# A change to a kernel

A Trainium2 kernel in Tile. Each change is traced through the code before it is run; then its result is given, and at the end why.

## The inputs

From the reference program:

~~~python
D_MODEL = 1024
BATCH = 1
SEQ = 1024
DEPTH = 1
DEC_BATCH = 8
DEC_SEQ = 8
PAST_LEN = 8192
PAGE_SIZE = 128
N_META = 16
H_A = 4
DV_A = D_MODEL // H_A
DK_A = DV_A // 2
CHUNK_A = 64
N_B = 64
H_B = D_MODEL // N_B
D_B = H_B * N_B
LORA_W = 64
LORA_A = 64
LORA_G = 128
D_FF = 2816
CONV_W = 3
LN_EPS = 1e-5
GN_EPS_B = 64e-5
ALPHA = (2 * DEPTH) ** 0.25
BETA = (8 * DEPTH) ** -0.25
P_A = 2 * H_A * DK_A + 2 * H_A * DV_A + 2 * H_A
P_B = 3 * D_B + LORA_W + LORA_A + LORA_G
OFF_B = 2 * D_MODEL + P_A
P_TOTAL = OFF_B + P_B
kernel_name = "hybrid_mlstm_rwkv7_gated_merge_convffn_step"
~~~

The reference program's inputs, by name, type and shape:

~~~text
x_prompt: float32 [1, 1024, 1024]
x_sample: float32 [8, 8, 1024]
state_mlstm_C: float32 [1, 8, 4, 128, 256]
state_mlstm_n: float32 [1, 8, 4, 128]
state_mlstm_m: float32 [1, 8, 4]
state_rwkv_S: float32 [1, 8, 16, 64, 64]
state_rwkv_shift: float32 [1, 8, 1024]
state_ffn_conv: float32 [1, 8, 2, 2816]
meta_tokens: float32 [16, 1024]
ln_in_g: float32 [1024]
ln_in_b: float32 [1024]
w_in: float32 [1, 1024, 8456]
b_if: float32 [1, 8]
mlstm_norm_g: float32 [1, 1024]
rwkv_mu: float32 [1, 3328]
rwkv_w0: float32 [1, 1024]
rwkv_w2: float32 [1, 64, 1024]
rwkv_a0: float32 [1, 1024]
rwkv_a2: float32 [1, 64, 1024]
rwkv_g2: float32 [1, 128, 1024]
rwkv_kk_scale: float32 [1, 1024]
rwkv_ka_scale: float32 [1, 1024]
rwkv_rk: float32 [1, 1024]
rwkv_lnx_g: float32 [1, 1024]
rwkv_lnx_b: float32 [1, 1024]
w_out: float32 [1, 1024, 1024]
ln1_g: float32 [1, 1024]
ln1_b: float32 [1, 1024]
ffn_w_up: float32 [1, 1024, 5632]
ffn_conv_w: float32 [1, 3, 2816]
ffn_conv_b: float32 [1, 2816]
ffn_w_down: float32 [1, 2816, 1024]
ln2_g: float32 [1, 1024]
ln2_b: float32 [1, 1024]
~~~

## The kernel

This version passes the check below. Parts that the changes do not touch are left out, as marked.

~~~python
import math
from contextlib import ExitStack
import concourse.bass as bass
import concourse.tile as tile
from concourse import mybir
from concourse._compat import with_exitstack
F32 = mybir.dt.float32
F32R = mybir.dt.float32r
AF = mybir.ActivationFunctionType
ALU = mybir.AluOpType
AX = mybir.AxisListType
P = 128
# ... lines 13 to 20 left out
NPASS = 3
W = 384
NP = 3
XCS = (346, 384, 384)
# ... lines 25 to 36 left out
class Trunk:
    def __init__(self, ctx, tc, i, o, cfg):
        self.lo_eng = tc.nc.vector
        self.ctx, self.tc, self.nc, self.i, self.o, self.cfg = ctx, tc, tc.nc, i, o, cfg
    def const(self, name, rows=slice(0, P)):
# ... lines 42 to 52 left out
    def split(self, src, width, w):
        nc = self.nc
        out = []
        for u in range(0, width, 512):
# ... lines 57 to 61 left out
            out.append((hi, lo))
# ... lines 63 to 71 left out
    def dense_fm(self, w, X, groups):
        for c0, n in groups:
            ps = self.psd.tile([P, 512], F32, name="d")
            for k in range(KT):
                self.mm3(ps[:, :n], w[k], (X[0][:, k, c0:c0 + n], X[1][:, k, c0:c0 + n]), k == 0, k == KT - 1)
            yield ps, c0, n
    def layer_norm(self, x, pool, g, b, n=P, eng=None):
        nc = self.nc
        r = slice(0, n)
        st = pool.tile([P, 2, 6], F32, name="lnst", bufs=2)
# ... lines 82 to 90 left out
        nc.scalar.activation(x, x, AF.Identity, bias=nm[r])
# ... lines 92 to 130 left out
    def setup_m(self, pool):
# ... lines 132 to 141 left out
        m0 = pool.tile([4, 8], F32, name="m0")
        nc.sync.dma_start(out=m0, in_=i["m0"])
        self.m0 = m0
# ... lines 145 to 164 left out
        lm = pool.tile([P, 4], F32, name="lm")
        nc.sync.dma_start(out=lm[:, 0:2], in_=i["lora_mu"])
        ts(lm[:, 2:4], lm[:, 0:2], -1.0, 1.0, op0=ALU.mult, op1=ALU.add)
        self.lm = lm
        self.carry = pool.tile([P, 26], F32, name="carry")
        self.mo = pool.tile([P, 2, 512], F32, name="S2")
        self.Xh = pool.tile([P, KT, W], F32R, name="Xh")
        self.Xl = pool.tile([P, KT, W], F32R, name="Xl")
        self.zz = pool.tile([P, KT, 2], F32, name="zz")
        nc.gpsimd.memset(self.zz, 0.0)
    def normalise(self, t):
        nc = self.nc
        x = self.xin.pop(t) if t in self.xin else self.load_x(t)
        self.layer_norm(x, self.mp, self.lng, self.lnb, P, self.nc.vector if t < self.cfg.get("tx", 1) else None)
        nc.sync.dma_start(out=self.xs_d[t], in_=x)
        if t == 0:
            nc.sync.dma_start(out=self.o["shift_s"], in_=x[7:64:8, :])
        if t == 8:
            nc.sync.dma_start(out=self.o["shift_p"], in_=x[127:128, :])
        return x
# ... lines 185 to 191 stand in the diff
        Xh, Xl = self.X[pas]
        def bank():
            return self.gh() if pas == 0 else self.psd.tile([P, 512], F32, name="d")
        def put(ps, dst):
            nc.scalar.copy(dst(Xh), ps)
            nc.vector.tensor_tensor(dst(Xl), ps, dst(Xh).bitcast(F32), op=ALU.subtract)
        if pas == 0:
            ps = bank()
            for k in range(KT):
                nc.tensor.transpose(ps[:, k * 8:k * 8 + 8], self.sh[0:8, k * 128:k * 128 + 128], ident[0:8, 0:8])
            put(ps[:, 0:64].rearrange("p (k q) -> p k q", q=8), lambda X: X[:, :, 0:72:9])
            z = self.zz
            nc.scalar.copy(Xh[:, :, 72:74], z)
            nc.scalar.copy(Xl[:, :, 72:74], z)
        for t in range(3 * pas, 3 * pas + 3):
            x = self.normed.pop(t) if t in self.normed else self.normalise(t)
            for kk in range(0, KT, 4):
                xv = x[:, kk * 128:kk * 128 + 512]
                ps = bank()
                for k in range(4):
# ... lines 212 to 218 left out
                else:
                    c0 = 90 + 128 * (t - 1) if pas == 0 else 128 * (t - 3 * pas)
                    put(pv, lambda X: X[:, kk:kk + 4, c0:c0 + 128])
                yield
        n, g0 = XCS[pas], XG0[pas]
        for X, d in zip((Xh, Xl), self.x_d):
            nc.sync.dma_start(out=d[:, :, g0:g0 + n], in_=X[:, :, 0:n].bitcast(F32))
    def reload_x(self, pas):
        n, g0 = XCS[pas], XG0[pas]
        for k in range(KT):
            for X, d in zip((self.Xh, self.Xl), self.x_d):
                self.nc.sync.dma_start(out=X[:, k, 0:n].bitcast(F32), in_=d[:, k, g0:g0 + n])
    def pieces(self, pas, ps, c0, n, dst):
        if pas:
            return [(ps[:, 0:n], dst[:, c0:c0 + n])]
        return [(ps[:, 0:72].rearrange("p (q t) -> p q t", q=8)[:, :, 1:9],
                 dst[:, 0:64].rearrange("p (q t) -> p q t", q=8)),
                (ps[:, 74:n], dst[:, 112:112 + n - 74])]
    def pieces4(self, pas, ps, c0, n, dst, m):
        out = []
        if pas == 0:
            out += [(ps[:, 0:72].rearrange("p (q t) -> p q t", q=8)[:, :, 1:9],
                     dst[:, 0, m, :].rearrange("p (q t) -> p q t", q=8)),
                    (ps[:, 74:90], dst[:, 0, 1 - m, 48:64])]
        m0 = 90 if pas == 0 else 0
        n0 = 1 if pas == 0 else 0
        v = ps[:, m0:n].rearrange("p (n e t) -> p n e t", e=2, t=64)
        return out + [(v[:, :, e, :], dst[:, n0:NP, e ^ m, :]) for e in range(2)]
    def lerp(self, pas, w, blk, mu, omu, dst, pool, m=0):
# ... lines 248 to 250 left out
        four = len(dst.shape) == 4
        pieces = (lambda a: self.pieces4(pas, a, 0, n, dst, m)) if four else (lambda a: self.pieces(pas, a, 0, n, dst))
        if pas == 0:
            nc.gpsimd.memset(dst[:, 0, 1 - m, 0:48] if four else dst[:, 64:112], 0.0)
        else:
            nc.gpsimd.tensor_scalar(sm[:, 0:1], self.carry[:, blk:blk + 1], 1.0, None, op0=ALU.mult)
        ps = self.psd.tile([P, 512], F32, name="d")
# ... lines 258 to 261 left out
        nc.scalar.activation(sm[:, 1:1 + n], ps[:, :n], AF.Copy, scale=mu)
        for (a, d), (b, _) in zip(pieces(ps), pieces(sm[:, 0:n])):
            nc.vector.scalar_tensor_tensor(d, a, omu, b, op0=ALU.mult, op1=ALU.add)
        if pas < NPASS - 1:
            nc.gpsimd.tensor_scalar(self.carry[:, blk:blk + 1], sm[:, n:n + 1], 1.0, None, op0=ALU.mult)
        yield
    def tanh_gate(self, pas, w, dst):
        nc = self.nc
        if pas == 0:
            nc.gpsimd.memset(dst[:, 64:112], 0.0)
        n = XCS[pas]
        ps = self.psd.tile([P, 512], F32, name="d")
# ... lines 274 to 277 left out
        for a, d in self.pieces(pas, ps, 0, n, dst):
            nc.scalar.activation(d, a, AF.Tanh, scale=0.5)
# ... lines 280 to 283 left out
    def lora(self, pas, w, pool):
        x = self.rs.tile([P, W], F32, name="sq")
        yield from self.lerp(pas, w, 24, self.lm[:, 0:1], self.lm[:, 2:3], x, pool)
        self.nc.scalar.activation(x[0:64], x[0:64], AF.Tanh)
        self.xwa = [self.rs.tile([P, W], F32R, name=n) for n in ("xw2", "xa2")]
        for m, (a, b) in zip(self.xwa, ((slice(0, 64), slice(64, 128)), (slice(64, 128), slice(0, 64)))):
            self.nc.scalar.copy(m[a], x[a])
            self.nc.vector.tensor_tensor(m[b], x[a], m[a].bitcast(F32), op=ALU.subtract)
    def lora_g(self, pas, w, pool):
# ... lines 293 to 295 left out
        nc.scalar.activation(x, x, AF.Tanh, scale=0.5)
# ... lines 297 to 299 left out
    def mlstm_gates(self, pas, pool):
# ... lines 301 to 308 left out
        for c0, n in self.groups[pas]:
            ps = self.psd.tile([P, 512], F32, name="d")
            for k in range(KT):
                self.mm3(ps[0:36, :n], (wh[:, k * 36:(k + 1) * 36], wl[:, k * 36:(k + 1) * 36]),
                         (Xh[:, k, c0:c0 + n], Xl[:, k, c0:c0 + n]), k == 0, k == KT - 1)
            nc.scalar.activation(li[:, c0:c0 + n], ps[0:4, :n], AF.Identity, bias=self.bif[0:4, :])
            nc.scalar.activation(fx[:, c0:c0 + n], ps[32:36, :n], AF.Identity, bias=self.bif[32:36, :])
        s = slice(0, XC)
        nc.scalar.activation(ax[:, s], fx[:, s], AF.Abs)
        nc.scalar.activation(ax[:, s], ax[:, s], AF.Exp, scale=-1.0)
        nc.scalar.activation(ax[:, s], ax[:, s], AF.Ln, bias=1.0)
# ... lines 320 to 325 left out
        if pas == 0:
            nc.vector.tensor_scalar(li[:, 0:72:9], self.m0, 1.0, None, op0=ALU.mult)
# ... lines 328 to 330 left out
            scan(b[:, 0:90], self.const("bmask", slice(0, 4)), lf[:, 0:90], 0.0, op0=ALU.mult, op1=ALU.add)
            nc.vector.memset(lf[:, 0:72:9], NEG)
            nc.vector.memset(lf[:, 72:74], NEG)
        for t in range(NM):
            c = slice(main0 + 128 * t, main0 + 128 * t + 128)
# ... lines 336 to 343 left out
        if pas < NPASS - 1:
# ... lines 345 to 358 left out
        mn = slice(main0, main0 + 128 * NM)
# ... lines 360 to 372 left out
        for t in range(NT):
            c0, n = self.tcols(pas, t)
            ps = self.gh()
            nc.tensor.transpose(ps[0:n, 0:128], RW[:, c0:c0 + n], self.const("ident"))
# ... lines 377 to 380 left out
        ps = self.gh()
        sel = self.const("sel", slice(32, 36)).rearrange("p (h c) -> p h c", h=4)
# ... lines 383 to 393 left out
    def mlstm_qkv(self, pas, h, pool, parts):
# ... lines 395 to 403 left out
        for n, (gs, ts) in enumerate(parts):
            first = len(parts) > 1
            def qk():
                for dst, nm, sc in ((q, "wq", 1.0), (k, "wk", 128 ** -0.5)):
                    w[nm] = w.get(nm) or self.wblock(i[nm][h])
                    for ps, c0, m in self.dense_fm(w[nm], X, [self.groups[pas][g] for g in gs]):
                        nc.scalar.mul(dst[:, c0:c0 + m], ps[:, :m], sc)
            if not first:
                qk()
            if wv is None:
# ... lines 414 to 416 left out
                for kq in range(4):
# ... lines 418 to 420 left out
                    ks = slice(kq * 2, kq * 2 + 2)
                    nc.scalar.copy(vh[:, ks], rv)
                    self.lo_eng.tensor_tensor(vl[:, ks], rv, vh[:, ks].bitcast(F32), op=ALU.subtract)
            for t in ts:
                c0, m = self.tcols(pas, t)
                ps = self.psd.tile([P, 512], F32, name="d")
                for kt in range(KT):
                    self.mm3(ps[0:m, 0:256], (X[0][:, kt, c0:c0 + m], X[1][:, kt, c0:c0 + m]),
# ... lines 429 to 433 left out
    def mlstm_head(self, pas, h, pool):
# ... lines 435 to 447 left out
        sel = self.const("sel", slice(0, 4)).rearrange("p (h c) -> p h c", h=4)
        for t in range(NT):
            c0, n = self.tcols(pas, t)
            cs = slice(c0, c0 + n)
# ... lines 452 to 457 left out
            mask = self.const("tri0", slice(0, 90)) if first else self.const("tri")
# ... lines 459 to 471 left out
            nc.scalar.activation(it[0:n, 0:257], pi[0:n, 0:257], AF.Copy, scale=CT[0:n, t, 1, h:h + 1])
# ... lines 473 to 475 left out
            if first:
                wm = pool.tile([P, 9], F32, name="wm")
                nc.vector.tensor_scalar(wm[0:n, :], self.const("rm9", slice(0, n)), CT[0:n, t, 3, h:h + 1], None, op0=ALU.mult)
# ... lines 479 to 490 left out
            else:
                tm = t - 1 if pas == 0 else t
                kw = pool.tile([P, 128], F32, name="kw", bufs=2)
                nc.scalar.activation(kw, pk[:, 0:128], AF.Copy, scale=CT[:, t, 3, h:h + 1])
# ... lines 495 to 498 left out
        if pas == NPASS - 1:
# ... lines 500 to 517 left out
        for cb in range(2):
            j = 2 * h + cb
            mo = self.mo[:, cb] if pas == NPASS - 1 and h == 3 else pool.tile([P, W], F32, name="mo", bufs=2)
# ... lines 521 to 533 left out
    def gate_o(self, pas, j, w, pool):
        th = self.tho[pas, j] = pool.tile([P, W], F32, name="tho", bufs=3)
        yield from self.tanh_gate(pas, w, th)
    def gate_a(self, pas, j, w, pool):
        nc = self.nc
        off = W * pas
        mA = pool.tile([P, W], F32, name="tho", bufs=3)
        nc.sync.dma_start(out=mA, in_=self.mA_d[j, :, off:off + W])
        th = pool.tile([P, W], F32, name="tho", bufs=3)
        yield from self.tanh_gate(pas, w, th)
        for t in (self.tho.pop((pas, j)), th):
            nc.vector.scalar_tensor_tensor(mA, t, 1.0, mA, op0=ALU.add, op1=ALU.mult)
        nc.sync.dma_start(out=self.gA_d[j, :, off:off + W], in_=mA)
    def gates_b(self, pas, j, w, pool):
# ... lines 548 to 554 left out
        th = pool.tile([P, W], F32, name="tho", bufs=3)
        yield from self.tanh_gate(pas, w, th)
        xg = self.xg
        def piece():
# ... lines 559 to 562 left out
        self.small += [(self.cfg.get("b1", 4), piece)]
# ... lines 564 to 578 left out
    def kr(e, m):
        s = 64 * (e ^ m)
        return slice(s, s + 64)
    def rwkv_k(self, pas, j, w, pool):
        nc, i = self.nc, self.i
        m = j % 2
        st = self.st[pas, j] = {}
        RA = pool.tile([P, NP, 4, 64], F32, name="RA", bufs=6)
        KB = pool.tile([P, NP, 4, 64], F32, name="KB", bufs=6)
        one, two = slice(0, 4, 3), slice(1, 3)
        rs, bs = (two, one) if m else (one, two)
        st.update(RA=RA, KB=KB, r=RA[:, :, rs, :], k=KB[:, :, rs, :], a=RA[:, :, bs, :], b=KB[:, :, bs, :])
        raw = self.wpool.tile([P, 512], F32, name="raw", bufs=3)[:, 0:256]
        nc.sync.dma_start(out=raw, in_=i["lora2"][j, :, 0:256])
        lw = [self.rs.tile([P, n], F32R, name=f"lw{n}", bufs=2) for n in (256, 128)]
        nc.scalar.copy(lw[0], raw)
        for q in (0, 64):
            a, c = slice(q, q + 64), slice(2 * q, 2 * q + 128)
            nc.gpsimd.tensor_tensor(lw[1][a], raw[a, c], lw[0][a, c].bitcast(F32), op=ALU.subtract)
        yield from self.lerp(pas, w, 8 + j, self.pt[:, j, 1:2], self.pd[:, j, 1:2], st["k"], pool)
        st["lw"] = lw
    def rwkv_r(self, pas, j, w, pool):
        nc = self.nc
        m = j % 2
        pt, pd, r_ = self.pt, self.pd, self.r
        mu = lambda n: pt[:, j, n:n + 1]
        dv = lambda n: pd[:, j, n:n + 1]
        tt, stt, ts = nc.vector.tensor_tensor, nc.vector.scalar_tensor_tensor, nc.vector.tensor_scalar
        act = nc.scalar.activation
        st = self.st[pas, j]
        r, k, a, b, lw = (st[n] for n in ("r", "k", "a", "b", "lw"))
# ... lines 610 to 621 stand in the diff
        sc = self.const("scan")
        nc.vector.tensor_tensor_scan(cw, sc[:, 64 * (pas > 0):64 * (pas > 0) + W], cw, 0.0, op0=ALU.mult, op1=ALU.add)
        act(Dt, cw, AF.Exp)
        act(cw, cw, AF.Exp, scale=-1.0)
        Di = cw
        pv = lambda x: x.rearrange("p (n e t) -> p n e t", e=2, t=64)
        sq = self.rs.tile([P, W], F32, name="sq")
        Dv, tv, sv = (pv(x) for x in (Dt, ta, sq))
        for e in range(2):
            act(sv[:, :, 1 - (e ^ m), :], k[:, :, e, :], AF.Square, scale=mu(5))
        nk = dv(5)
        for e in range(2):
            q = 1 if pas == 0 and e == 0 else 0
            stt(a[:, q:, e, 1:64], k[:, q:, e, 1:64], nk, Dv[:, q:, e, 0:63], op0=ALU.mult, op1=ALU.mult)
        ts(a[:, :, :, 0], k[:, :, :, 0], nk, None, op0=ALU.mult)
        if pas == 0:
            a0, k0, d0 = (x.rearrange("p (q t) -> p q t", q=8) for x in (a[:, 0, 0, :], k[:, 0, 0, :], Dt[:, 0:64]))
            stt(a0[:, :, 1:8], k0[:, :, 1:8], nk, d0[:, :, 0:7], op0=ALU.mult, op1=ALU.mult)
            ts(a0[:, :, 0], k0[:, :, 0], nk, None, op0=ALU.mult)
        yield from units
        n2 = r_["n2"]
        ps = self.psc.tile([P, 512], F32, name="y", bufs=2)
        for p in range(NP):
            self.mm(ps[:, 2 * p:2 * p + 2], sq[:, p * 128:(p + 1) * 128], self.const("bones2"))
        c = slice(6 * m, 6 * m + 6)
# ... lines 647 to 658 left out
        nc.gpsimd.tensor_scalar(gg, ta, dv(7), dv(8), op0=ALU.mult, op1=ALU.add)
        pts = ts if (pas, j) == (0, 0) else nc.gpsimd.tensor_scalar
        pts(ta, ta, 1.0, dv(6), op0=ALU.add, op1=ALU.mult)
# ... lines 662 to 665 left out
        if m:
            self.un[pas, j // 2] = dict(n2L=n2L)
        yield
    def pairs(self, pas, u):
        return [(m, self.st[pas, 2 * u + m]) for m in range(2)]
    def rwkv_g(self, pas, u, pool):
        nc = self.nc
        tt = nc.vector.tensor_tensor
        un = self.un[pas, u]
        A21 = un["A21"] = pool.tile([P, 12, 32], F32, name="A21", bufs=2)
        Gd = self.r["Gd"][:, 0:384].rearrange("p (t c) -> p t c", c=12)
        done, total = 0, 5 if pas == 0 else 4
        for m, st in self.pairs(pas, u):
# ... lines 679 to 681 left out
            for e in range(2):
                kr, br = self.kr(e, m), self.kr(1 - e, m)
                rc, ac = kr.start, br.start
                for p0, p1, smp in [(0, 1, 1), (1, NP, 0)] if pas == 0 and e == 0 else [(0, NP, 0)]:
                    mi = self.const("minc_s" if smp else "minc")
                    ms = self.const("mstr_s" if smp else "mstr")
                    n = p1 - p0
                    G = self.gbank().rearrange("p h (c x) -> p h c x", x=128)
                    for p in range(p0, p1):
                        for h in range(2):
                            hr = slice(64 * h, 64 * h + 64)
                            self.mm(G[:, h, p - p0, :], KB[hr, p, 2 * e:2 * e + 2, :], RA[hr, p, 2 * e:2 * e + 2, :])
                    def all_(rows, mask, cols, x):
                        return mask[rows, cols].unsqueeze(1).unsqueeze(1).broadcast_to([x, 2, n, cols.stop - cols.start])
                    hc = lambda t, rows: t[rows].rearrange("p (h c) x -> p h c x", h=2)[:, :, p0:p1, :]
                    for f in range(2):
                        q = slice(br.start + 32 * f, br.start + 32 * f + 32)
                        o = Gd[q, :, 6 * m:6 * m + 6].rearrange("p t (h c) -> p h c t", h=2)[:, :, p0:p1, :]
                        tt(o, G[q, :, 0:n, ac + 32 * f:ac + 32 * f + 32], all_(q, ms, slice(32 * f, 32 * f + 32), 32), op=ALU.mult)
                    q = slice(br.start, br.start + 32)
                    o = hc(A21[:, 6 * m:6 * m + 6], q)
                    if smp:
                        tt(o, G[q, :, 0:n, ac + 32:ac + 64], all_(q, ms, slice(32, 64), 32), op=ALU.mult)
                    else:
                        nc.scalar.copy(o, G[q, :, 0:n, ac + 32:ac + 64])
                    every = slice(0, P)
# ... lines 708 to 714 stand in the diff
        m = j % 2
        yield from self.lerp(pas, w, 16 + j, self.pt[:, j, 2:3], self.pd[:, j, 2:3], v4 if m else v, pool, m)
    def rwkv_t(self, pas, u, pool):
        nc = self.nc
        tt = nc.vector.tensor_tensor
        n2L, LX = self.un[pas, u]["n2L"], self.r["LX"]
        g = self.r["Gd"][:, 0:384]
        nc.vector.transpose(LX, bass.AP(g.tensor, g.offset, [list(g.ap[0]), [12, 32], [1, 32]]))
        tt(LX, LX, n2L.unsqueeze(2).broadcast_to([P, 32, 32]), op=ALU.mult)
        nc.gpsimd.memset(LX.rearrange("p t s -> p (t s)")[:, 0:1024:33], 1.0)
        for s in range(1, 31):
            m = 31 - s
            tm = pool.tile([P, 240], F32, name="tm")
            tv_ = tm[:, 0:m * s].rearrange("p (t s) -> p t s", s=s)
            tt(tv_, LX[:, s + 1:, s:s + 1].broadcast_to([P, m, s]),
# ... lines 730 to 738 stand in the diff
        st = self.st[pas, j]
        v = st["v"]
        bon = self.rb.tile([P, W], F32, name="bon", bufs=4)
        pv = lambda x: x.rearrange("p (n e t) -> p n e t", e=2, t=64)
        nc.gpsimd.tensor_tensor(pv(bon), st["r"], st["k"], op=ALU.mult)
        hi, lo = (pool.tile([P, W], F32R, name=n) for n in ("cw", "Dt"))
        rk = self.pt[:, j, 7:8]
        nc.scalar.mul(hi, bon, rk)
        nc.vector.scalar_tensor_tensor(lo, bon, rk, hi.bitcast(F32), op0=ALU.mult, op1=ALU.subtract)
        def piece():
            ps = self.psc.tile([P, 512], F32, name="y", bufs=2)
            for x in (hi, lo):
                self.mm(ps[:, :W], self.ones, x, x is hi, x is lo)
            if m:
                for e in range(2):
                    nc.vector.tensor_tensor(pv(bon)[:, :, e], pv(ps[:, :W])[:, :, e], pv(v)[:, :, 1 - e], op=ALU.mult)
# ... lines 755 to 761 stand in the diff
        un = self.un[pas, u]
# ... lines 763 to 769 stand in the diff
        Tn = pool.tile([P, 32, 32], F32, name="T1", bufs=2)
        nc.vector.transpose(Tn, LX.rearrange("p t s -> p s t"))
        yield m0 + 0.1
        P1 = A21
# ... lines 774 to 787 stand in the diff
        nc.scalar.copy(TT[:, 1, :, cs], Tx[:, :, cs])
        yield m0 + 0.15
        yield from (m0 + 0.17 for _ in product(P1, Tx, 32, 0, lambda w, h0: nc.scalar.copy(
            TT[h0, 1, :, cs].rearrange("p t c -> p c t"), w[h0])))
        if pas == 0:
            yield m0 + 0.2
            for m, st in self.pairs(pas, u):
                j = 2 * u + m
                S0 = pool.tile([P, 32, 32], F32, name="S0", bufs=2).rearrange("p a b -> p (a b)")
                S0 = S0.rearrange("p (s q x) -> p s q x", s=2, x=64)
                nc.gpsimd.memset(S0[0:64, 1], 0.0)
                nc.gpsimd.memset(S0[64:128, 0], 0.0)
                RAm = pool.tile([P, 32, 32], F32, name="T1", bufs=2).rearrange("p a b -> p (a b)")
                nc.gpsimd.memset(RAm, 0.0)
                nc.sync.dma_start(out=S0[0:64, 0], in_=i["S0"][j, 0:64])
                nc.sync.dma_start(out=S0[64:128, 1], in_=i["S0"][j, 64:128])
                for sl in range(2):
                    nc.gpsimd.tensor_scalar(
                        bass.AP(RAm.tensor, RAm.offset + 64 * sl, [list(RAm.ap[0]), [136, 8], [1, 8]]),
                        st["RA"][:, 0, sl, :].rearrange("p (q t) -> p q t", q=8), 1.0, None, op0=ALU.mult)
                st["smp"] = S0, RAm.rearrange("p (q s t) -> p q s t", s=2, t=64)
        yield 9
    def rwkv_chain(self, pas, u, pool):
        nc = self.nc
        tt, stt, ts = nc.vector.tensor_tensor, nc.vector.scalar_tensor_tensor, nc.vector.tensor_scalar
        ident = self.const("ident")
        un = self.un[pas, u]
        TT = un["TT"]
        prs = self.pairs(pas, u)
# ... lines 817 to 823 stand in the diff
            nc.tensor.transpose(pw[:, 0, :], st["v"][:, p * 128:(p + 1) * 128], ident)
            for n in range(2):
                nc.tensor.transpose(pw[:, 1 + n, :], st["KB"][:, p, 2 * n:2 * n + 2, :].rearrange("p a b -> p (a b)"), ident)
            VU = pool.tile([P, 2, 128], F32, name="VU", bufs=4)
            KBT = pool.tile([P, 2, 128], F32, name="KBT", bufs=4)
            for e in range(2):
                kr = self.kr(e, m)
# ... lines 831 to 838 stand in the diff
                krs, brs = ([self.kr(x, m) for m in range(2)] for x in (e, 1 - e))
                smp = pas == 0 and p == 0 and e == 0
                meta = pas == 0 and p == 0 and e == 1
                ch = 2 * p + e
                SD = []
                if not (smp or meta):
                    for m, st in prs:
                        sd = pool.tile([P, 128], F32, name="SD", bufs=4)
                        nc.gpsimd.tensor_scalar(sd, S2[m], st["DL"][:, ch:ch + 1], None, op0=ALU.mult)
                        SD.append(sd)
                yr = self.psc.tile([P, 512], F32, name="y", bufs=2)
                yy, rr = yr[:, 0:128], yr[:, 128:256]
                for w in range(2):
                    for m, st in prs:
                        at = (e ^ m) ^ w
                        rows, o = (brs[m], rr) if w else (krs[m], yy)
                        if smp:
                            S0, RAm = st["smp"]
                            for b in range(8):
                                self.mm(o[rows], RAm[:, b, at, :], S0[:, :, b, :], b == 0 and w == 0, False, True)
                        elif not meta:
                            self.mm(o[rows], st["RA"][:, p, 2 * e + at, :], S2[m], w == 0, False, True)
                for h in range(2):
                    for m, st in prs:
                        self.mm(rr[brs[m], hh[h]], st["Gk"][krs[m], h * NP + p, :], now[m][0][krs[m], e, hh[h]],
                                meta, meta or h == 1, True)
                Rs = pool.tile([P, 128], F32, name="Rs", bufs=2)
                nc.scalar.copy(Rs, rr)
                yield
                up = self.psc.tile([P, 512], F32, name="u")
                for h in range(2):
                    for m in range(2):
                        self.mm(up[brs[m], hh[h]], TT[brs[m], :, :, 6 * m + h * NP + p], Rs[brs[m], hh[h]])
                for m in range(2):
# ... lines 873 to 878 stand in the diff
                    for m in range(2):
                        VUm = pool.tile([P, 8, 128], F32, name="T1", bufs=2)
                        tt(VUm, now[m][0][:, e, :].unsqueeze(1).broadcast_to([P, 8, 128]),
                           self.const("rm8").unsqueeze(2).broadcast_to([P, 8, 128]), op=ALU.mult)
                        for h in range(2):
                            self.mm(sb[hh[h], m, :], now[m][1][:, e, hh[h]], VUm[:, :, hh[h]])
                else:
                    sp = self.psc.tile([P, 512], F32, name="u")
                    for m in range(2):
                        for h in range(2):
                            self.mm(sp[hh[h], 64 * m:64 * m + 64], now[m][1][:, e, hh[h]], now[m][0][:, e, hh[h]], skip=True)
                for h in range(2):
                    for m, st in prs:
                        self.mm(yy[krs[m], hh[h]], st["Gr"][:, e, h * NP + p, :], now[m][0][:, e, hh[h]],
                                meta, meta or h == 1, True)
                for m, st in prs:
                    DL = st["DL"]
                    for h in range(2):
                        hs = hh[h]
                        if smp:
                            Sn = st["smp"][0][hs, h]
                            tt(Sn, sb[hs, m, :].rearrange("p (q x) -> p q x", x=64), Sn, op=ALU.add)
                            tt(Sn, Sn, DL[hs, 8:16].unsqueeze(2).broadcast_to([64, 8, 64]), op=ALU.mult)
                            nc.sync.dma_start(out=self.o["S_s"][2 * u + m, hs], in_=Sn)
                        elif meta:
                            ts(S2[m][hs, hs], sp[hs, 64 * m:64 * m + 64], DL[hs, ch:ch + 1], None, op0=ALU.mult)
                        else:
                            stt(S2[m][hs, hs], sp[hs, 64 * m:64 * m + 64], DL[hs, ch:ch + 1], SD[m][hs, hs],
                                op0=ALU.mult, op1=ALU.add)
# ... lines 908 to 913 stand in the diff
                    nc.sync.dma_start(out=self.o["S_p"][2 * u + m, hh[h], :], in_=S2[m][hh[h], hh[h]])
    def rwkv_back(self, pas, u):
        nc, i = self.nc, self.i
        off = W * pas
        tt, stt, ts = nc.vector.tensor_tensor, nc.vector.scalar_tensor_tensor, nc.vector.tensor_scalar
        act = nc.scalar.activation
        ident = self.const("ident")
        un = self.un.pop((pas, u))
        Yt, pt = un["Yt"], self.pt
        bons = [self.st.pop((pas, 2 * u + m))["bon"] for m in range(2)]
        last = (pas, u) == (NPASS - 1, 3)
        eng = nc.vector if last else nc.gpsimd
        ysq = self.rb.tile([P, 12, 64], F32, name="ysq")
        yv = Yt.rearrange("p n e (h x) -> p (n e h) x", h=2)
        sm_ = self.rb.tile([P, 12], F32, name="ysum", bufs=2)
        nc.vector.tensor_reduce(sm_, yv, axis=AX.X, op=ALU.add)
        ts(sm_, sm_, -1.0 / 64, None, op0=ALU.mult)
        eng.tensor_tensor(yv, yv, sm_.unsqueeze(2).broadcast_to([P, 12, 64]), op=ALU.add)
        act(ysq, yv, AF.Square)
        va = self.rb.tile([P, 12], F32, name="yvar", bufs=2)
# ... lines 934 to 939 left out
        ps = self.gbank()
# ... lines 941 to 944 left out
        for m in range(2):
            j = 2 * u + m
            hb = hbs[:, m * W:(m + 1) * W]
            for e in range(2):
                kr = self.kr(e, m)
                act(hb.rearrange("p (n e t) -> p n e t", e=2, t=64)[:, :, e],
                    ps[:, e, 0:W].rearrange("p (n t) -> p n t", t=128)[:, :, kr], AF.Identity,
                    bias=pt[:, j, 9:10], scale=pt[:, j, 8:9])
# ... lines 953 to 969 left out
    def load_m(self, pas, pool):
        mt = self.mt[pas] = []
        for k in range(0, KT, 2):
            t = pool.tile([P, NP, 4, 64], F32, name=("KB", "RA")[pas], bufs=6).rearrange("p n a t -> p (n a t)")
            for h in range(2):
                t_ = t[:, h * W:h * W + W]
                self.nc.sync.dma_start(out=t_, in_=self.mg_d[k + h, :, W * pas:W * pas + W])
                mt.append(t_)
    def build_m(self, pas, pool):
        nc = self.nc
        for k in range(KT):
            for src, c0, n in self.MROWS[pas]:
                m, h = self.mt[pas][k][:, src:src + n], self.Xh[:, k, c0:c0 + n]
                nc.scalar.copy(h, m)
                nc.vector.tensor_tensor(self.Xl[:, k, c0:c0 + n], m, h.bitcast(F32), op=ALU.subtract)
            yield
    def out_a(self, pas, m, w):
        nc = self.nc
        n, o = self.MN[pas], self.MO[pas]
        sm = self.rs.tile([P, W + 2], F32, name="sm")[:, 0:n]
        ps = self.psd.tile([P, 512], F32, name="d")
        for kt in range(KT):
            self.mm3(ps[:, :n], w[kt], (self.Xh[:, kt, 0:n], self.Xl[:, kt, 0:n]), kt == 0, kt == KT - 1)
            if kt < KT - 1:
                yield
        nc.scalar.copy(sm, ps[:, :n])
# ... lines 996 to 1002 stand in the diff
        pool = scope.enter_context(self.tc.tile_pool(name="r", bufs=1))
        self.rwkv_static(pool)
        def job(f, dram, n, m, extra=0):
            pas, u = steps[n]
            return (dram[2 * u + m], lambda w: f(pas, 2 * u + m, w, pool), 8 + extra)
        def gates(n):
            return [job(f, i[x], n, m) for m in range(2)
                    for f, x in ((self.gates_b, "wgb"), (self.gate_o, "wo"), (self.gate_a, "wga"))]
        queue = [x for n in range(N) for x in gates(n)]
        share = self.cfg.get("ga", [0] + [6] * 8 + [5, 5, 5, 9, 0, 0])
        def jobs(n):
            out = []
            mine = [queue.pop(0) for _ in range(share[n + 2])]
            vs = [job(self.rwkv_v, i["wv_b"], n + 1, m) for m in range(2)] if 0 <= n + 1 < N else []
            new = n + 2 in starts
            lora = lambda f, b, pas: (i["wlora"][b], lambda w: f(pas, w, pool), 8)
            if new:
                pas = steps[n + 2][0]
                out += vs + mine
                if pas:
                    out.append((None, lambda w: iter([self.reload_x(pas)]), 1))
                out.append(lora(self.lora, 0, pas))
            if n + 2 < N:
                for m in range(2):
                    out.append(job(self.rwkv_k, i["wk_b"], n + 2, m, 1))
                    out.append(job(self.rwkv_r, i["wr"], n + 2, m, 2))
            if not new:
                out += vs
                if n + 1 in starts:
                    out.append(lora(self.lora_g, 1, steps[n + 1][0]))
                out += mine
            for pas in {N - 1: (0,), N: (1,)}.get(n, ()):
                out.append((None, lambda w, pas=pas: self.build_m(pas, pool), 8))
                out += [(i["w_out_b"][m], lambda w, m=m, pas=pas: self.out_a(pas, m, w), 8) for m in range(KT)]
            return out
        plan = {n: jobs(n) for n in range(-2, N + 1)}
        flat = [(n, *x) for n in plan for x in plan[n]]
        def dense():
            ready = {}
            since = 0
            self.small = []
# ... lines 1044 to 1047 left out
            for m, (n, dram, f, _) in enumerate(flat):
                while at < n:
                    while self.small:
                        self.small.pop(0)[1]()
# ... lines 1052 to 1054 left out
                nxt = next((q for q in range(m + 1, len(flat)) if flat[q][1] is not None), len(flat))
                first = True
                if not self.small:
                    since = 0
                for _ in f(ready.pop(m, None)):
                    if first:
                        fetch(nxt)
                        first = False
                    yield False
                    since += 1
                    if self.small and since >= self.small[0][0]:
                        self.small.pop(0)[1]()
                        since = 0
            while self.small:
                self.small.pop(0)[1]()
            while True:
                yield True
        D = dense()
        def inner(n):
            for f in (self.rwkv_g, self.rwkv_t, self.rwkv_mid):
                yield from f(*steps[n], pool)
        inside = {}
        for n in range(-2, N + 1):
            chain = self.rwkv_chain(*steps[n], pool) if 0 <= n < N else iter(())
# ... lines 1079 to 1096 stand in the diff
                    back_at = next(back, 9)
                for m, x in inside.items():
# ... lines 1099 to 1106 stand in the diff
            for _ in chain:
                pass
            for _ in back:
                pass
            for _ in inside.pop(n + 1, (0, ()))[1]:
                pass
            if n < N:
                while not end:
                    end = next(D)
            else:
                while not end:
                    end = next(D)
                scope.close()
    groups = {pas: [(0, XCS[pas])] for pas in range(NPASS)}
    def phase1(self, early, p1, rs):
        tc, nc = self.tc, self.nc
        self.rs = rs
        self.normed = {}
        with tc.tile_pool(name="psg1", bufs=2, space=bass.MemoryType.PSUM) as self.psg, tc.tile_pool(name="m", bufs=1) as mp:
            self.mp = mp
# ... lines 1127 to 1131 left out
            for n, _ in enumerate(self.build_x(0)):
# ... lines 1133 to 1139 left out
            for pas in range(NPASS):
                self.mlstm_gates(pas, mp)
                for h in range(4):
# ... lines 1143 to 1146 left out
                    if pas < NPASS - 1:
# ... lines 1148 to 1152 left out
                    elif h == 0:
# ... lines 1154 to 1158 left out
        with tc.tile_pool(name="psg2", bufs=1, space=bass.MemoryType.PSUM) as self.psg:
            with tc.manual_schedule(engines={mybir.EngineType.PE}):
                self.rwkv([(pas, u) for pas in range(NPASS) for u in range(4)])
    def phase2(self, early):
# ... lines 1163 to 1166 left out
        with tc.tile_pool(name="psg3", bufs=2, space=bass.MemoryType.PSUM) as self.psg, tc.tile_pool(name="p2", bufs=1) as pp:
# ... lines 1168 to 1170 left out
            with tc.tile_pool(name="wo", bufs=1) as wp:
                def rows(t, x, ot, n):
# ... lines 1173 to 1177 left out
                    for u in range(2):
# ... lines 1179 to 1181 left out
                        us = slice(u * 512, (u + 1) * 512)
                        stt(x[0:n, us], x[0:n, us], ALPHA, ps[0:n], op0=ALU.mult, op1=ALU.add)
                    self.layer_norm(x[0:n], wp, g, b, n, nc.vector if t > self.cfg.get("tv", 6) else None)
                    nc.sync.dma_start(out=x1_d[t, 0:n], in_=x[0:n])
                    return x
                def moving(t, x, n):
                    for kk in range(0, KT, 4):
# ... lines 1189 to 1192 left out
                        c = slice(0, 66) if t == 0 else slice(66 + 128 * (t - 1), 66 + 128 * t)
# ... lines 1194 to 1198 left out
                for k in range(KT):
                    if k == self.cfg.get("kw", KT - 1):
# ... lines 1201 to 1215 left out
                for t in range(6):
                    c0, n = (0, 66) if t == 0 else (66 + 128 * (t - 1), 128)
                    ot = wp.tile([P, KT, 128], F32, name="ot", bufs=2)
                    nc.sync.dma_start(out=ot[:, :, 0:n], in_=self.o_d.rearrange("k p c -> p k c")[:, :, c0:c0 + n])
# ... lines 1220 to 1223 left out
                for m in range(KT):
                    self.lo_eng = nc.vector if m % self.cfg.get("lm", 2) == 0 else nc.gpsimd
# ... lines 1226 to 1231 left out
                for u in range(3):
                    x = self.S2.rearrange("p j x -> p (j x)") if u == 2 else wp.tile([P, D], F32, name="xr", bufs=2)
                    with tc.high_priority(offset=self.cfg.get("hr", 1000)):
                        xs.append(rows(6 + u, x, ob[u], 128))
# ... lines 1236 to 1238 left out
                for u in range(3):
                    with tc.high_priority(offset=self.cfg.get("hm", 1000)):
# ... lines 1241 to 1261 left out
    def up(self, f, parts):
# ... lines 1263 to 1271 left out
        for gs in parts:
            h0, h1 = max(gs[0][0] - 2, 0), gs[-1][0] + gs[-1][1] - 2
            m0 = max(h0, 64)
            wg = wg or self.wblock(i["w_up"][f])
            for ps, c0, n in self.dense_fm(wg, self.X1, gs):
                if c0 == 0:
# ... lines 1278 to 1280 left out
                    nc.scalar.activation(cvq, pq, AF.Identity, bias=w(3), scale=w(2))
                    nc.scalar.activation(cvt[:, 64:n - 2], ps[:, 66:n], AF.Identity, bias=w(3), scale=w(2))
                else:
                    nc.scalar.copy(ag[:, 16 + c0:16 + c0 + n], ps[:, :n])
                    nc.scalar.activation(cvt[:, c0 - 2:c0 - 2 + n], ps[:, :n], AF.Identity, bias=w(3), scale=w(2))
            for tap in (1, 0):
                if h0 == 0:
                    stt(cvq, agq[:, :, tap:tap + 8], w(tap), cvq, op0=ALU.mult, op1=ALU.add)
                stt(cvt[:, m0:h1], ag[:, 16 + tap + m0:16 + tap + h1], w(tap), cvt[:, m0:h1], op0=ALU.mult, op1=ALU.add)
            nc.scalar.activation(cvt[:, h0:h1], cvt[:, h0:h1], AF.Gelu_apprx_tanh)
            wv = wv or self.wblock(i["w_up"][NFF + f])
            for ps, c0, n in self.dense_fm(wv, self.X1, gs):
                if c0 == 0:
                    tt(cvt[:, 0:64], ps[:, 0:64], cvt[:, 0:64], op=ALU.mult)
                    d, a = cvt[:, 64:n - 2], ps[:, 66:n]
                else:
                    d, a = cvt[:, c0 - 2:c0 - 2 + n], ps[:, :n]
# ... lines 1298 to 1302 left out
    def ffn(self, fp, first, acc):
# ... lines 1304 to 1307 left out
        sizes = self.cfg.get("fb", [1] + [3] * 7)
        blocks = [list(range(sum(sizes[:q]), sum(sizes[:q + 1]))) for q in range(len(sizes))]
        for blk in blocks:
            hs, ws = [], []
            for f in blk:
# ... lines 1313 to 1318 left out
                for c0, n in [(64, NH - 64)] if f < NFF - 1 else [(64, 298), (362, 364), (726, 362)]:
                    c = slice(c0 - 64, c0 - 64 + n)
                    self.parts(cvt[:, c0:c0 + n], hh[:, c], hl[:, c], nc.vector)
                hs.append((hh, hl, hb))
                wdh = fp.tile([P, D], F32R, name="wdh", bufs=2 * B)
                wdl = fp.tile([P, D], F32R, name="wdl", bufs=2 * B)
                for n in range(2):
                    c = slice(n * 512, n * 512 + 512)
# ... lines 1327 to 1330 left out
                ws.append((wdh, wdl))
# ... lines 1332 to 1337 left out
            for t in range(9):
                c0 = 128 * (t - 1)
                for nb in range(2):
                    ns = slice(nb * 512, (nb + 1) * 512)
                    ps = self.psc.tile([P, 512], F32, name="y", bufs=2)
                    for u, ((hh, hl, hb), (wh, wl)) in enumerate(zip(hs, ws)):
                        first, last = u == 0, u == len(blk) - 1
                        if t == 0:
# ... lines 1346 to 1351 left out
                            elif last:
                                self.mm(ps, hb, wh[:, ns], False, True)
                        else:
                            self.mm3(ps, (hh[:, c0:c0 + 128], hl[:, c0:c0 + 128]), (wh[:, ns], wl[:, ns]), first, last)
                    m = 64 if t == 0 and len(blk) == 1 else 128
                    tt(acc[0:m, t, ns], ps[0:m], acc[0:m, t, ns], op=ALU.add)
                if blk is blocks[-1]:
# ... lines 1359 to 1364 left out
                    self.layer_norm(x, fp, g, b, n, nc.vector if t > self.cfg.get("te", 6) else None)
# ... lines 1366 to 1371 left out
def trunk_kernel(ctx, tc, ins, outs, cfg):
    k = Trunk(ctx, tc, ins, outs, cfg)
# ... lines 1374 to 1379 left out
def _constants():
# ... lines 1381 to 1395 left out
    half = np.arange(P) // 64
    put("bones", (half[:, None] == half[None]).astype(f))
    put("bones2", (half[:, None] == np.arange(2)[None]).astype(f))
# ... lines 1399 to 1418 left out
def _layout(inp):
# ... lines 1420 to 1432 left out
    for n in (1024, 1024, 512, 512, 1024, 1024, 4, 4, 1024, 1024, 1024, 128, 128):
        o.append(o[-1] + n)
# ... lines 1435 to 1463 left out
    d["m0"] = ac(x["state_mlstm_m"][0].T)
# ... lines 1465 to 1480 left out
def _build(arrays, cfg):
# ... lines 1482 to 1486 left out
    with tile.TileContext(nc, schedule_with_timeline_sim=True) as tc:
        trunk_kernel(tc, ins, outs, cfg)
# ... lines 1489 to 1509 left out
~~~

## The check

Each version is built for the chip and then run in the instruction-level simulator with its race detector on. The run must end, and the outputs must be finite and agree with the reference within bounds. A version can fail by a data race, a semaphore race, a deadlock, NaN or inf, wrong values, a read of memory that it has not written, or a refusal by the build. The simulator fills memory that was never written with NaN and refuses most reads of bytes that still belong to an earlier tile. Tile gives a tile its slot at its first write; tiles of one tag take their slots in the order in which the code first writes them, while other ready work may be reordered; a deadlock over slots is found when the kernel is built.

## Change 1, to the kernel above

~~~diff
--- before.py
+++ after.py
@@ -185,7 +185,12 @@
     def gh(self):
         return self.psg.tile([P, 512], F32, name="g")
     def gbank(self):
+        self.complete()
         return self.psg.tile([P, 2, 512], F32, name="gg")
+    def complete(self):
+        rest, self.rest = self.rest, None
+        if rest:
+            rest()
     def build_x(self, pas):
         nc, i = self.nc, self.i
         ident = self.const("ident")
@@ -610,12 +615,13 @@
         cw, Dt, ta = (pool.tile([P, W], F32, name=n) for n in ("cw", "Dt", "ta"))
         units = self.lerp(pas, w, j, mu(0), dv(0), r, pool)
         zs = self.gbank()
-        for n, (dst, bias) in enumerate(((cw, dv(3)), (ta, dv(4)))):
+        for n in range(2):
             rows = slice(64 * n, 64 * n + 64)
             x, ps = self.xwa[n], zs[:, n, 0:W]
             self.mm(ps, lw[0][:, 2 * rows.start:2 * rows.start + 128], x, True, False)
             self.mm(ps, lw[1][rows], x[rows], False, True)
-            act(dst, ps, AF.Tanh, bias=bias, scale=0.5)
+        for n, (dst, bias) in enumerate(((cw, dv(3)), (ta, dv(4)))):
+            act(dst, zs[:, n, 0:W], AF.Tanh, bias=bias, scale=0.5)
         for _ in range(4):
             yield next(units)
         ts(cw, cw, DECAY_C, DECAY_C, op0=ALU.mult, op1=ALU.add)
@@ -708,7 +714,7 @@
                     tt(hc(Gr[:, e], every), G[:, :, 0:n, rc:rc + 64], all_(every, mi, slice(0, 64), P), op=ALU.mult)
                     tt(hc(Gk, kr), G[kr, :, 0:n, ac:ac + 64], all_(kr, ms, slice(0, 64), 64), op=ALU.mult)
                     done += 1
-                    yield self.cfg.get("g0", 0.5) + self.cfg.get("gw", 0.3) * done / total
+                    yield self.cfg.get("g0", 0.42) + self.cfg.get("gw", 0.3) * done / total
     def rwkv_v(self, pas, j, w, pool):
         v = self.st[pas, j]["v"] = pool.tile([P, W], F32, name="v", bufs=4)
         v4 = v.rearrange("p (n e t) -> p n e t", e=2, t=64)
@@ -730,9 +736,9 @@
                LX[:, s:s + 1, 0:s].broadcast_to([P, m, s]), op=ALU.mult)
             tt(LX[:, s + 1:, 0:s], LX[:, s + 1:, 0:s], tv_, op=ALU.add)
             if s % 2 == 0:
-                yield self.cfg.get("t0", 0.82) + self.cfg.get("tw", 0.1) * s / 30
+                yield self.cfg.get("t0", 0.87) + self.cfg.get("tw", 0.75) * s / 30
         tt(LX, LX, n2L.unsqueeze(1).broadcast_to([P, 32, 32]), op=ALU.mult)
-        yield self.cfg.get("t0", 0.82) + self.cfg.get("tw", 0.1)
+        yield self.cfg.get("t0", 0.87) + self.cfg.get("tw", 0.75)
     def rwkv_bonus(self, pas, j, pool):
         nc = self.nc
         m = j % 2
@@ -755,7 +761,7 @@
             else:
                 nc.vector.tensor_tensor(bon, ps[:, :W], v, op=ALU.mult)
                 self.rwkv_bonus(pas, j + 1, pool)
-        self.small += [(4, piece)]
+        self.small += [(6, piece)]
         st["bon"] = bon
     def rwkv_mid(self, pas, u, pool):
         nc, i = self.nc, self.i
@@ -763,7 +769,7 @@
         LX, TT, A21 = self.r["LX"], self.r["TT"][u % 2], un["A21"]
         un["TT"] = TT
         cs = slice(0, 12)
-        m0 = self.cfg.get("m0", 1.75) if (pas, u) != (0, 0) else self.cfg.get("m00", 1.78)
+        m0 = self.cfg.get("m0", 1.78) if (pas, u) != (0, 0) else self.cfg.get("m00", 1.78)
         yield m0
         Tx = pool.tile([P, 32, 32], F32, name="T1", bufs=2)
         nc.vector.transpose(Tx, LX)
@@ -774,14 +780,18 @@
         def product(lhs, rhs, rows, out, done):
             ps = self.gbank()
             pw = [ps[:, n, 0:384].rearrange("p (c x) -> p c x", x=32) for n in range(2)]
-            for c0, c1 in ((0, 6), (6, 12)):
-                for c in range(c0, c1):
+            def half(c0):
+                for c in range(c0, c0 + 6):
                     for w, q in zip(pw, (0, 64)):
                         self.mm(w[q + out:q + out + 32, c, :], lhs[q + rows:q + rows + 32, c, :], rhs[q + rows:q + rows + 32, :, c])
-                if c0 == 0:
-                    yield
-            for w, q in zip(pw, (0, 64)):
-                done(w, slice(q + out, q + out + 32))
+            def rest():
+                half(6)
+                for w, q in zip(pw, (0, 64)):
+                    done(w, slice(q + out, q + out + 32))
+            half(0)
+            self.rest = rest
+            yield
+            self.complete()
         yield from (m0 + 0.12 for _ in product(A21, Tn, 0, 32, lambda w, h1: nc.scalar.copy(P1[h1], w[h1])))
         for q in (0, 64):
             nc.scalar.copy(TT[q:q + 32, 0, :, cs], Tx[q:q + 32, :, cs])
@@ -817,7 +827,7 @@
         S2 = [self.S2[:, 2 * u + m, :] for m, _ in prs]
         Yt = un["Yt"] = self.rb.tile([P, NP, 2, 128], F32, name="Yt", bufs=2)
         hh = [slice(64 * h, 64 * h + 64) for h in range(2)]
-        def transposed(p, m):
+        def transposed(p, m, prs=prs):
             st = prs[m][1]
             ps = self.pst.tile([P, 512], F32, name="t")
             pw = ps.rearrange("p (c x) -> p c x", x=128)
@@ -831,8 +841,9 @@
                 nc.scalar.copy(VU[kr, e, :], pw[kr, 0, :])
             nc.scalar.copy(KBT, pw[:, 1:3, :])
             return VU, KBT
-        now = [transposed(0, m) for m in range(2)]
-        yield
+        if (pas, u) == (0, 0):
+            self.ahead = [transposed(0, m) for m in range(2)]
+        now = self.ahead
         for p in range(NP):
             nxt = []
             for e in range(2):
@@ -873,6 +884,8 @@
                     nc.scalar.copy(now[m][0][brs[m], e, :], up[brs[m], 0:128])
                 if p + 1 < NP:
                     nxt.append(transposed(p + 1, e))
+                elif (pas, u) != (NPASS - 1, 3):
+                    nxt.append(transposed(0, e, self.pairs(*((pas, u + 1) if u < 3 else (pas + 1, 0)))))
                 yield
                 if smp:
                     sb = self.gbank()
@@ -908,6 +921,7 @@
                 nc.scalar.copy(Yt[:, p, e, :], yy)
                 yield
             now = nxt
+        self.ahead = now
         if pas == NPASS - 1:
             for m in range(2):
                 for h in range(2):
@@ -996,7 +1010,7 @@
         nc.sync.dma_start(out=self.o_d[m, :, o:o + n], in_=sm)
         yield
     def rwkv(self, steps):
-        self.st, self.un, self.tho, self.mt = {}, {}, {}, {}
+        self.st, self.un, self.tho, self.mt, self.rest = {}, {}, {}, {}, None
         i, N = self.i, len(steps)
         starts = tuple(range(0, N, 4))
         scope = ExitStack()
@@ -1079,18 +1093,18 @@
             back = self.rwkv_back(*steps[n - 1]) if n >= 1 else iter(())
             back_at = 0.0
             if n + 2 < N:
-                inside[n + 2] = [0.5, inner(n + 2)]
+                inside[n + 2] = [0.42, inner(n + 2)]
                 if n + 2 in starts:
                     inside[n + 2][0] = self.cfg.get("i0", 1.06)
-            if 0 <= n < N:
-                self.rwkv_bonus(steps[n][0], 2 * steps[n][1], pool)
             if n == N - 1:
                 for pas in range(2):
                     self.load_m(pas, pool)
-            rounds = 1 + 18
+            rounds = 18
             units = sum(x[2] for x in plan[n])
             given, end = 0, False
             for r in range(rounds):
+                if r == 12 and 0 <= n + 1 < N:
+                    self.rwkv_bonus(steps[n + 1][0], 2 * steps[n + 1][1], pool)
                 with self.tc.high_priority(offset=self.cfg.get("hp", 1000)):
                     next(chain, None)
                 while back_at * (self.cfg.get("bk", 1.3) if n == N else 1) <= r / rounds:
@@ -1099,8 +1113,8 @@
                     now = n + r / rounds - (m - 2)
                     while x[0] <= now and "n2L" in self.un.get(steps[m], ()):
                         x[0] = next(x[1], 9)
-                        if m in starts and x[0] < self.cfg.get("t0", 0.82):
-                            x[0] = max(x[0], now + self.cfg.get("id", 0.02))
+                        if m in starts and x[0] < self.cfg.get("t0", 0.87):
+                            x[0] = max(x[0], now + self.cfg.get("id", 0.05))
                 while not end and given < units * (r + 1) / rounds:
                     end = next(D)
                     given += 1
~~~

### Trace

1. The hunks in order.
- `gbank` calls `complete()`, which runs a pending `self.rest`; tag "gg" in `psg2`, `bufs=1`, two banks.
- `rwkv_r`: four matmuls into `zs` first, then both Tanh reads.
- `rwkv_g`, `rwkv_t`: yield marks become 0.42 + 0.3x and 0.87 + 0.75x.
- `rwkv_bonus`: `piece` delay 4 to 6.
- `rwkv_mid`: `m0` 1.78; `product` split into `half(0)` and `rest`.
- `rwkv_chain`: `transposed` takes `prs`; the p = 0 transposes move to the end of the previous chain, kept in `self.ahead`; first `yield` removed; tags "t" (1 slot), "VU", "KBT" (4 slots each).
- `rwkv`: `self.rest = None`; `inside` start 0.42; `rwkv_bonus` for step n+1 called at `r == 12` of round-set n; `rounds = 18`; `id` 0.05. Tags "bon" (4), "cw", "Dt" (1 each).

2. Is `self.rest` set before any `gbank`? `rwkv` sets it on its first line. The printed `gbank` callers (`rwkv_r`, `rwkv_g`, `product`, chain, `rwkv_back`) run under `rwkv`; phase 1 prints only `gh()`. Callers in left-out lines cannot be seen.

3. `product`. Before: `ps` half written, `yield`, then the other half. Now a foreign `gbank()` first runs `rest()`: `half(6)` and `done` are traced before the new "gg" tile exists, so the old tile's readers precede the new tile's first write. On resume `complete()` finds `None`, or runs `rest` itself. Could it find another product's `rest`? A second product calls `gbank()` before `self.rest = rest`, which flushes the first; each `rest` is cleared as it is taken, so it runs once. The first product writes `P1[h1]`, rows q+32..q+64, and reads `A21` rows q..q+32: disjoint, same as its arguments `0, 32`. q = 0 writes bank 0, q = 64 bank 1, so the two row tiles keep separate banks.

4. `rwkv_r`. `zs[:, 0]` and `zs[:, 1]` are different banks; each group opens with `True`. Both reads come before the first `yield`, so no `gbank()` falls between. `cw`, `ta` get their first writes in the same order. Closed.

5. Yield count of the chain: 3 p × 2 e × 3 yields = 18, equal to `rounds`. At r = 0 the first `next` runs to the `Rs` yield. `self.ahead = now` runs in `for _ in chain: pass`, before chain n+1 reads `now = self.ahead` at its first `next`. `nxt` at p = 2 is [transposed(0, 0), transposed(0, 1)], indexed by m as `now[m]` needs. The last step (2, 3) leaves `nxt` empty and nothing reads it.

6. Are step n+1's `v` and `KB` traced before the look-ahead? It falls on chain calls 14 and 17 (r = 13, 16). `KB` is finished by `rwkv_r` in round-set n−1. `v` comes from `vs` in `plan[n]`. Not-new case: k, r jobs cost 9+10+9+10 = 38, v jobs end at 46 and 54. With share 6, units = 54+48 = 102 (110 with `lora_g`); given after r = 11 is 68 or more. For n = 7 (share 5, `lora_g`): 102; n = 8: 94, after r = 11 given 63 ≥ 54. For n = 9, `new` is false (11 not in starts), share 9: 38+16+72 (9+1 = 10 not a start) = 126, given 84. For n = 10: `share[12]` = 9, no k/r, vs first. Counting the list, [0], eight 6s (indices 1–8), 5, 5, 5 (9–11), 9 (12): n = 9 uses index 11 = 5, so units are 94 and given 63, which corrects the figure above and still exceeds 54. New case: vs first. For n = −1: 38+16+8+48 = 110, given 74. So `st["v"]` is complete by r = 12 everywhere, which also serves the new `rwkv_bonus` call.

7. VU/KBT slots. Live: two of `now`, two of `nxt`. At the first look-ahead (p = 2, e = 0) the fifth-oldest tile is p = 1's, whose last readers were traced in p = 1. Four slots suffice; at (0, 0) the two initial tiles start the same rotation. `self.pairs(pas, u+1)` reads `self.st`, whose entries are popped only in `rwkv_back` two round-sets later.

8. `rwkv_bonus` earlier. It reads `st["r"]`, `st["k"]` of step n+1, traced in round-set n−1. "cw"/"Dt" have one slot: `hi`, `lo` are first written at r = 12, after both `rwkv_r` jobs of round-set n where these ended at unit 38, but before them in new cases, where they come near the end. New case n = 2: vs 16, mine 48, reload 1, lora 8 = 73, k 82, r(m=0) 82–92, k 101, r(m=1) 111. After r = 11 given = 74, so `hi`/`lo` are written at unit 74; `piece` must precede `rwkv_r`'s Tanh write to `cw` at unit 83, else the in-order PE queue holds the `piece` matmul behind matmuls that may need "gg" freed by that Tanh. `since` resets while `small` is empty, so piece(m=0) fires about 6 units later, near 80, and writes a second `hi`/`lo`; piece(m=1) would fire near 86, after `cw` is allocated at 83. The Tanh into `cw` then waits for `hi`(m=1), read by a PE matmul traced about unit 86. Between them on PE: `rwkv_r`'s lerp matmuls (tag "d", no need of `cw`), and possibly a `gbank` user (`rwkv_g` is blocked on "n2L" for step 4; `product` of step 3 runs at now ≥ 1.9, r ≥ 17, unit > 105). `rwkv_back` takes its bank on left-out marks. Only PE is manually scheduled, so the Tanh may be deferred on ScalarE. The real yield counts of `lerp` stand in left-out lines, and `since` may already have advanced from a `gates_b` piece. With n = 6 (share[8] = 6) the numbers repeat. This is a possible slot cycle, not a shown one.

9. "bon" slots: step n−1's two are read by `rwkv_back` in round-set n, step n's two are live, step n+1's first is the fifth. Its gpsimd write waits for back(n−1)'s reader, normally traced by r = 12; the marks are left out. No PE work ahead of back depends on that write except `piece`, later still.

10. New marks. `rwkv_t` ends at 1.62 < `m0` = 1.78, and `LX` of step m is read by the transposes at 1.78–1.88, while step m+1's `rwkv_t` overwrites it when? `inside` iterates m first. Step m+1 resumes past its last `rwkv_g` mark 0.72 at now ≥ 0.72, i.e. r = 13 (0.722), where step m stands at 1.722, before its `Tx` at 1.78. The last g yield is 0.42+0.3 = 0.72, so `rwkv_t`(m+1) starts with `nc.vector.transpose(LX, ...)` at r = 13, and step m's `nc.vector.transpose(Tx, LX)` comes at r = 15 (1.833 ≥ 1.78).

11. Is `LX` one buffer? Both use `self.r["LX"]`, with no `u % 2` index, unlike `TT`. Before: last g mark 0.8, resumed at r/19 ≥ 0.8 (r = 16), `Tx` at 0.75 (r = 15), `Tn` before the yield m0+0.1, so reads came first. Now the order looks reversed, unless left-out lines 679–681 or a yield after `done` shift it. `done` reaches `total` = 4 after both m (two e each gives 2 per m; pas 0: 3 per m, 6 against `total` 5). For pas 0 the last mark is 0.42+0.36 = 0.78, r = 15, after step m's reads in the same round. For pas > 0, `G` trips are 2 per m, 4 in all, mark 0.72. Precedence: `total = 5 if pas == 0 else 4`; the old marks were 0.86 and 0.8. For step 5: LX overwritten at r = 13 of round-set 3, step 4's `Tx` at r = 15. "n2L" of step 5 is present from unit 38 of 110 (r = 6). Step 4's `TT` is then built from step 5's partly reduced `LX`: finite, wrong.

12. Ranking. The `LX` overwrite is ordered by Tile and holds on every schedule for steps 5 onward; the slot cycle of step 8 is only possible. The forecast is wrong values, with some chance of overflow or a build deadlock first.

Verdict before the run: it gives wrong values (chance of passing: 10 in 100).

### Result

The version produced NaN or inf.

~~~text
NonfiniteError: dt.float32@Yt_15266_set:[[768, 128], [1, 768]]_acted has 47645 nonfinite elements, 48.46700032552083%
~~~

## Trying a fix

Step 11 found it: the 47645 nonfinite elements (48.467 percent) of `Yt_15266_set:..._acted` fit chains that compound a wrong `TT`. A repair must hold the next `LX` write back past r = 15; a leading `t0` mark does so and leaves PE order alone.

~~~diff
--- before.py
+++ after.py
@@ -726,4 +726,5 @@
         n2L, LX = self.un[pas, u]["n2L"], self.r["LX"]
         g = self.r["Gd"][:, 0:384]
+        yield self.cfg.get("t0", 0.87)
         nc.vector.transpose(LX, bass.AP(g.tensor, g.offset, [list(g.ap[0]), [12, 32], [1, 32]]))
         tt(LX, LX, n2L.unsqueeze(2).broadcast_to([P, 32, 32]), op=ALU.mult)
~~~

The first write of `LX` for step m+1 now falls at r = 16 (0.889), after both reads for step m at r = 15. A step in `starts` is already past 0.87 and goes straight on. `rwkv_t` has no PE work and its later marks stay, so the build should still pass. `Gd` is read later, yet before the next `rwkv_g`. The remaining risk is `n2L`, read until 1.62, whose allocation is likely in left-out lines. Chance of passing: 85 in 100.

The patched version passed the check.

The run confirms the check passes with the extra mark; the patched version was not run on a chip. It cures the fault, giving up only the early trace of `rwkv_t`'s opening, rounds 13 to 16. "A repair must hold the next `LX` write back past r = 15" is too strong: round 15 serves too, as pas 0 shows, because `inside` resumes step m first. The `n2L` allocation was a guess at left-out lines. No other printed place needs mending.

## Why change 1 failed

`self.r["LX"]` is one buffer for all steps. Tile orders its uses as the code traces them, so the yield marks, the number of rounds and the order in which `inside` resumes the steps decide which step's data a read finds.

Before the change the marks protected these lines: with 19 rounds, step m's reads came at round 15 and the overwrite by a next step not in `starts` at round 16, or at round 17 where the next step is in pas 0 (last mark 0.86).

The harm shows as overflow because `TT` feeds `up`, `VU` and `S2`, chunk after chunk, so the values likely grow until `rwkv_back` meets them. The growth itself was not printed by a run. A chip would be harmed too, since the wrong order is the traced program order.

The trace in hindsight. Steps 10 and 11 found the overwrite, with the right rounds. Step 11 then ended "finite, wrong", and step 12 ranked wrong values above "some chance of overflow". Finiteness was assumed: no step followed the bad `TT` onward. The printed code shows that the copy read at round 15 misses the closing `n2L` multiply. It also shows `TT` entering `up`, then `S2[m]`, which later chunks read back through `self.mm(o[rows], st["RA"][...], S2[m], ...)`, and the result being squared in `rwkv_back`. An error compounding over up to six chunks a step, carried into the next pass, pointed to overflow.

Step 12's "steps 5 onward" is too wide: step 8 is in `starts`, begins at 1.06 and overwrites nothing early. The slot cycle suspected in step 8 over "cw"/"Dt" did not arise: the patched version keeps those lines and builds. That step also placed the first `product` too late: it takes its bank after `yield m0 + 0.1`, mark 1.88, met at round 16 (1.889) with 99 of 111 units given, not at round 17; the slip has no bearing on the fault.

To carry over. When yield marks of interleaved generators are retuned, compute for every single-buffered shared tile the round of the last read and of the next step's first write; where both fall in one round, the order in which the generators are resumed decides. If the wrong data enters a recurrence or skips a scaling step, follow its magnitude before calling it finite.
